# A change to a kernel

A Trainium2 kernel in raw Bass. Each change is traced through the code before it is run; then its result is given, and at the end why.

## The inputs

From the reference program:

~~~python
D_MODEL = 1024
BATCH = 1
SEQ = 512
DEPTH = 1
EXPAND = 2
D_MIX = EXPAND * D_MODEL
HEAD_DIM = 64
D_SSM = D_MIX // 2
D_ATT = D_MIX - D_SSM
H_SSM = D_SSM // HEAD_DIM
H_ATT = D_ATT // HEAD_DIM
SSM_GROUPS = 2
SSM_HPG = H_SSM // SSM_GROUPS
D_STATE = 128
CONV_K = 4
CONV_DIM = D_SSM + 2 * SSM_GROUPS * D_STATE
SSD_CHUNK = 128
DT_MIN = 0.001
DT_MAX = 0.1
ATT_BLOCK = 128
N_EXPERT_GROUPS = 4
EXPERTS_PER_GROUP = 8
N_EXPERTS = N_EXPERT_GROUPS * EXPERTS_PER_GROUP
D_EXPERT = D_MODEL // 4
TOP_K_IN_GROUP = 2
EPS = 1e-6
OFF_Z = 0
OFF_XBC = OFF_Z + D_SSM
OFF_DT = OFF_XBC + CONV_DIM
OFF_Q = OFF_DT + H_SSM
OFF_K = OFF_Q + D_ATT
OFF_V = OFF_K + D_ATT
OFF_F = OFF_V + D_ATT
IN_COLS = OFF_F + H_ATT
kernel_name = "hybrid_ssd_fox_hmoe"
_drawn_inputs = setup_inputs
def setup_inputs(seed: int = 0) -> dict:
    key = jax.random.key(seed)
    ks = jax.random.split(key, 24)
    f32 = jnp.float32
    nrm = lambda k, shp, sc: (jax.random.normal(k, shp, f32) * sc).astype(f32)
    gain = lambda k, shp: 1.0 + 0.05 * jax.random.normal(k, shp, f32)
    dt0 = jnp.exp(jax.random.uniform(ks[5], (DEPTH, H_SSM), f32, np.log(DT_MIN), np.log(DT_MAX)))
    return {
        "x": jax.random.normal(ks[0], (BATCH, SEQ, D_MODEL), f32),
        "norm_mix_w": gain(ks[1], (DEPTH, D_MODEL)),
        "w_in": nrm(ks[2], (DEPTH, D_MODEL, IN_COLS), D_MODEL ** -0.5),
        "conv_w": nrm(ks[3], (DEPTH, CONV_K, CONV_DIM), CONV_K ** -0.5),
        "conv_b": nrm(ks[4], (DEPTH, CONV_DIM), 0.01),
        "dt_bias": dt0 + jnp.log(-jnp.expm1(-dt0)),
        "a_log": jnp.log(jax.random.uniform(ks[6], (DEPTH, H_SSM), f32, 1.0, 16.0)),
        "d_skip": gain(ks[7], (DEPTH, H_SSM)),
        "ssm_norm_w": gain(ks[8], (DEPTH, D_SSM)),
        "q_norm_w": gain(ks[9], (DEPTH, HEAD_DIM)),
        "k_norm_w": gain(ks[10], (DEPTH, HEAD_DIM)),
        "fox_f_bias": 3.0 + 0.5 * jax.random.normal(ks[11], (DEPTH, H_ATT), f32),
        "att_out_norm_w": gain(ks[12], (DEPTH, D_ATT)),
        "w_out": nrm(ks[13], (DEPTH, D_MIX, D_MODEL), D_MIX ** -0.5),
        "norm_ffn_w": gain(ks[14], (DEPTH, D_MODEL)),
        "w_router_group": nrm(ks[15], (DEPTH, D_MODEL, N_EXPERT_GROUPS), D_MODEL ** -0.5),
        "b_router_group": nrm(ks[16], (DEPTH, N_EXPERT_GROUPS), 0.01),
        "w_router_expert": nrm(ks[17], (DEPTH, D_MODEL, N_EXPERTS), D_MODEL ** -0.5),
        "b_router_expert": nrm(ks[18], (DEPTH, N_EXPERTS), 0.01),
        "w_expert_gate": nrm(ks[19], (DEPTH, N_EXPERTS, D_MODEL, D_EXPERT), D_MODEL ** -0.5),
        "w_expert_up": nrm(ks[20], (DEPTH, N_EXPERTS, D_MODEL, D_EXPERT), D_MODEL ** -0.5),
        "w_expert_down": nrm(ks[21], (DEPTH, N_EXPERTS, D_EXPERT, D_MODEL), D_EXPERT ** -0.5),
    }
def setup_inputs(seed=0):
    import zlib
    import numpy as np
    out = dict(_drawn_inputs(seed))
    spreads = {}
    factors = {'conv_b': 4.764, 'b_router_group': 7.827, 'b_router_expert': 6.448}
    for name, (base, spread) in spreads.items():
        noise = np.random.default_rng([zlib.crc32(name.encode()), seed]).standard_normal(out[name].shape)
        drawn = base * np.exp(spread * noise) if base else spread * noise
        out[name] = __import__('jax').numpy.asarray(drawn.astype(out[name].dtype))
    for name, factor in factors.items():
        out[name] = (out[name] * factor).astype(out[name].dtype)
    return out
~~~

## The kernel

This version passes the check below. Parts that the changes do not touch are left out, as marked.

~~~python
from contextlib import ExitStack
import concourse.bass as bass
from concourse import mybir
ALU = mybir.AluOpType
ACT = mybir.ActivationFunctionType
AX = mybir.AxisListType.X
F32 = mybir.dt.float32
F32R = mybir.dt.float32r
BF16 = mybir.dt.bfloat16
I32 = mybir.dt.int32
P = 128
D = 1024
T = 512
TC = T // P
KC = D // P
H = 16
HD = 64
# ... lines 18 to 27 left out
DE = 256
EPS = 1e-6
MASKED = -1e30
CAP = 64
NPAIR = NE // 2
TURN = 8
ROUNDS = T // CAP + 1
NGU, NDN = 3, 4
AHEAD = 12
NO_ROW = 4 * T
BLK = 512
# ... lines 39 to 48 left out
T_X, T_QK, T_SY, T_P, T_END = 8, 18, 34, 42, 106
# ... lines 50 to 56 left out
def hybrid_layer(nc, x, norm_mix_w, w_in, conv_w, conv_b, dt_bias, a_log, d_skip, ssm_norm_w, q_norm_w, k_norm_w,
                 fox_f_bias, att_out_norm_w, w_out, norm_ffn_w, w_router_group, b_router_group, w_router_expert,
                 b_router_expert, w_expert_gate, w_expert_up, w_expert_down, out):
    x, out, w_in, w_out = x[0], out[0], w_in[0], w_out[0]
    x2_dram = nc.dram_tensor("x2_rows", [T, D], F32).ap()
    slots_dram = nc.dram_tensor("slots", [ROUNDS * CAP * NE, 4], I32).ap()
    slots_by_pos = slots_dram.rearrange("(s e) w -> s (e w)", e=NE)
    with ExitStack() as ctx:
# ... lines 65 to 76 left out
        def sem(name):
            if name not in sems:
                sems[name] = ctx.enter_context(nc.semaphore(name))
            return sems[name]
        m = {}
        m.update(overlay("region_w", 52,
                         [("raw", [P, RAW, BLK], F32), ("wh", [P, HL, BLK], F32R), ("wl", [P, HL, BLK], F32R)],
                         [("dn1", [P, 2, 2, D], F32), ("gu1", [P, 2, 2, KC, DE], F32)]))
        m.update(overlay("region_qk", 48,
                         [("xin", [P, TC, D], F32), ("hTf", [P, KC, T], F32), ("xTh", [P, KC, T], F32R)],
                         [("qT", [P, KC, T], F32), ("kT", [P, KC, T], F32), ("X", [P, TC, D], F32)],
                         [("gu0", [P, 2, 2, KC, DE], F32), ("dn0", [P, 2, 2, D], F32)]))
        m.update(overlay("region_h", 16, [("hTh", [P, KC, T], F32R)], [("ayTh", [P, KC, T], F32R)],
                         [("xg", [P, 2, D], F32), ("xgT", [P, 2, KC, P], F32)]))
        m.update(overlay("region_s", 51,
# ... lines 92 to 94 left out
                         [("pad_s", [P, 28 * 256], F32), ("dec", [P, 2, BLK], F32), ("M", [P, 2, BLK], F32), ("Xs", [P, DS], F32),
                          ("Hst", [P, DS], F32), ("y", [P, DS], F32), ("yo", [P, BLK], F32), ("cbs", [P, 256], F32)],
                         [("pad_y", [P, 16 * 256], F32), ("syTh", [P, KC, T], F32R), ("syTl", [P, KC, T], F32R)],
                         [("ayTl", [P, KC, T], F32R)],
                         [("gu2", [P, 2, 2, KC, DE], F32), ("dn2", [P, 2, 2, D], F32)]))
        m.update(overlay("region_t", 14,
                         [("sq", [P, BLK], F32), ("qn", [P, 2, BLK], F32), ("slot_init", [P, 512], I32),
# ... lines 102 to 105 left out
                         [("x2T", [P, 2, KC, P], F32), ("lg", [P, TC, NG + NE], F32), ("pick_tok01", [P, 2, 2, CAP], F32)],
                         [("pick_tok23", [P, 2, 2, CAP], F32), ("pad_k", [P, 256], F32), ("pick", [P, 2 * TC, CAP], F32),
# ... lines 108 to 110 left out
                         [("sg", [P, DE], F32), ("hid", [P, DE], F32), ("hidT", [P, 2, DE], F32), ("yrow", [P, 2, D], F32),
# ... lines 112 to 115 left out
        ident, tri, stri, ones = (sb(n, [P, P]) for n in ("ident", "tri", "stri", "ones"))
# ... lines 117 to 127 left out
        sp, lf, cum, tot, ncum, ecum, dte, etot = (m[n] for n in ("sp", "lf", "cum", "tot", "ncum", "ecum", "dte", "etot"))
# ... lines 129 to 136 left out
        iota = sb("iota", [P, CAP])
# ... lines 138 to 153 left out
        ps = [ctx.enter_context(nc.psum_tensor(f"bank{i}", [P, 512], F32)) for i in range(8)]
# ... lines 155 to 170 left out
        def slot_source(i):
            kind, j = BLOCKS[i // KC]
            k = i % KC
            if kind in ("so", "ao"):
                r = (DS if kind == "ao" else 0) + k * P
                return w_out[r:r + P, j * BLK:(j + 1) * BLK]
            c = {"xbc": OFF_XBC, "z": OFF_Z, "q": OFF_Q, "k": OFF_K, "v": OFF_V}[kind] + j * BLK
            return w_in[k * P:(k + 1) * P, c:c + BLK]
        def pass_bank(n):
            return ps[7] if n == 2 else ps[n % 2]
        def pass_read(eng, n):
            if n < N_XBC:
                eng.wait_ge(sem("z_silu"), n - N_Z + 1)
            elif n < N_QK:
                eng.wait_ge(sem("up_copied"), n - N_XBC + 1)
            elif n < N_V:
                eng.wait_ge(sem("qk_scaled"), n - N_QK + 1)
            elif n < N_SO:
                eng.wait_ge(sem("v_copied"), n - N_V + 1)
            else:
                eng.wait_ge(sem("residual_added"), n - N_SO + 1)
        def slot_read(eng, i):
            b, k = divmod(i, KC)
            if k < KC - 1:
                eng.wait_ge(sem("slot_used"), b * (KC - 1) + k + 1)
            else:
                eng.wait_ge(sem("pass_done"), 4 * b + 4)
# ... lines 198 to 201 left out
        def low_made(eng, what, i):
            by = low_engine(what, i)
            eng.wait_ge(sem(f"{what}_low_{by}"), sum(low_engine(what, k) == by for k in range(i + 1)))
        def low_part(eng, what, i, low, full, high):
            eng.wait_ge(sem(what + "_high"), i + 1)
            eng.tensor_tensor(low, full, high.bitcast(F32), ALU.subtract).then_inc(sem(f"{what}_low_{low_engine(what, i)}"), 1)
        def weight_low(eng, i):
            low_part(eng, "w", i, wl[:, i % HL, :], raw[:, i % RAW, :], wh[:, i % HL, :])
        def chunk_cols(c, half):
            return slice(half * KC // 2, (half + 1) * KC // 2), slice(c * P, (c + 1) * P)
        def chunk_banks(c):
            return (ps[2], ps[3]) if c % 2 == 0 else (ps[5], ps[6])
        def output_low(eng, k):
            low_part(eng, "yT", k, m["syTl"][:, k, :], yTf[:, k % 2, :], m["syTh"][:, k, :])
# ... lines 216 to 228 left out
        def t_read(eng, i):
            if i < T_X:
                eng.wait_ge(sem("x_mixed"), 2 * TC)
            elif i < T_QK:
                eng.wait_ge(sem("x_rows"), i - T_X + 1)
            elif i < T_SY:
                eng.wait_ge(sem("qkT_stored"), i - T_QK + 1)
            elif i < T_P:
                eng.wait_ge(sem("yT_scaled"), i - T_SY + 1)
            else:
                pt_stored(eng, i - T_P)
        def x2T_stored(eng, n):
            eng.wait_ge(sem("x2T_front"), n)
            eng.wait_ge(sem("x2T_back"), n)
        def pt_stored(eng, v):
            eng.wait_ge(sem("pt_stored_act" if v % 2 == 0 else "pt_stored_dve"), v // 2 + 1)
# ... lines 245 to 248 left out
        def rank_columns(c):
            return ps[6][:, 0:NE] if c == TC - 1 else ps[7][:, c * NE:(c + 1) * NE]
        def pick_tok(c):
            return m["pick_tok01" if c < 2 else "pick_tok23"][:, c % 2]
        def square_sink(c):
            first = HL - 2 if c == TC - 1 else 0
            return wl[:, first:first + 2, :].rearrange("p s d -> p (s d)")
        def load_weight_slot(sp, i):
            if i >= RAW:
                low_made(sp, "w", i - RAW)
# ... lines 259 to 269 stand in the diff
                eng.wait_ge(sem(f"dn_in{p % NDN}"), 32 * (p // NDN + 1))
                return m[f"dn{p % NDN}"]
            b = r4 % 2
            eng.wait_ge(sem(f"dn_in{b}"), (p - b) * 16 + 32 * (len(range(b, NPAIR, NDN)) + 1 - NPAIR // 2))
            return m[f"dn{b}"]
        def load_gate_up(sp, p, b, wrap=False, parts=(0, 1, 2, 3)):
            e = p % NPAIR if wrap else p
            for half in range(2):
                for which, w in ((0, w_expert_gate), (1, w_expert_up)):
                    if 2 * half + which not in parts:
# ... lines 280 to 293 stand in the diff
                src = w_expert_down[0][bass.ds(e + half * NPAIR, 1)].rearrange("e (p k) n -> p (e k n)", p=P)
                sp.dma_start(m[f"dn{b}"][:, half, :, :].rearrange("p k n -> p (k n)"), src).then_inc(sem(f"dn_in{b}"), 16)
        def more_experts(eng, expert):
            eng.wait_ge(sem("most_known"), 1)
            over_cap = eng.value_load(most_i[0:1, 0:1])
            with eng.If(over_cap > CAP):
                with eng.Fori(NPAIR // 4, ROUNDS * NPAIR // 4) as it:
                    for r in range(4):
                        expert(it * 4 + r, r)
        block = ctx.enter_context(nc.Block())
        @block.sync
        def _(sp):
# ... lines 306 to 355 left out
            load_down(sp, 2, 2)
            load_gate_up(sp, 2, 2, parts=(2, 3))
# ... lines 358 to 360 left out
            load_down(sp, 1, 1)
            def last_slots_used(k):
                sp.wait_ge(sem("slot_used"), (NSLOT // KC - 1) * (KC - 1) + k + 1)
            for c in range(TC):
                if c == TC - 1:
                    sp.wait_ge(sem("f_squared"), TC - 1)
                    last_slots_used(1)
                    load_gate_up(sp, 1, 1, parts=(2,))
                    last_slots_used(3)
                    load_gate_up(sp, 1, 1, parts=(0,))
                    last_slots_used(5)
                    load_gate_up(sp, 1, 1, parts=(3,))
# ... lines 373 to 376 left out
            load_gate_up(sp, 1, 1, parts=(1,))
            load_gate_up(sp, 2, 2, parts=(0, 1))
            sp.wait_ge(sem("xg_in0"), 16)
            sp.wait_ge(sem("x2_out"), 16 * TC)
            sp.wait_ge(sem("out_stored"), 16 * TC)
            sp.wait_ge(sem("f_squared"), TC)
            sp.wait_ge(sem("x2_transposed"), 2 * TC)
            load_down(sp, 3, 3)
            sp.wait_ge(sem("gate_up_done"), 1)
            load_gate_up(sp, 3, 0)
# ... lines 387 to 399 stand in the diff
                sp.wait_ge(sem("gate_up_done"), NPAIR)
                sp.wait_ge(sem("down_done"), NPAIR)
                with sp.Fori(NPAIR // 2, ROUNDS * NPAIR // 2) as it:
                    for b in range(2):
                        sp.wait_ge(sem("gate_up_done"), it * 2 + (b - 1))
                        load_gate_up(sp, it * 2 + b, b, True)
                        sp.wait_ge(sem("down_done"), it * 2 + (b - 1))
                        load_down(sp, it * 2 + b, b, True)
                for j in range(2):
# ... lines 409 to 413 left out
        def _(pool):
            count = [0]
            def step():
                count[0] += 1
                return count[0]
            def lows(first, end):
                for i in range(first, end):
                    if low_engine("w", i) == "pool":
                        weight_low(pool, i)
# ... lines 423 to 437 stand in the diff
            pool.wait_ge(sem("pool_seq"), step())
            pool.memset(mask_att[:], 0.0).then_inc(sem("pool_seq"), 1)
            pool.wait_ge(sem("pool_seq"), step())
            pool.affine_select(out=mask_ssd[:], in_=mask_ssd[:], compare_op=ALU.is_ge, fill=MASKED, base=0,
                               pattern=[[1, P]], channel_multiplier=-1).then_inc(sem("pool_seq"), 1)
            pool.wait_ge(sem("pool_seq"), step())
            pool.affine_select(out=mask_att[:], in_=mask_att[:], compare_op=ALU.is_ge, fill=MASKED, base=0,
                               pattern=[[-1, P]], channel_multiplier=1).then_inc(sem("pool_seq"), 1)
            pool.wait_ge(sem("pool_seq"), step())
            pool.memset(hsel[:], 0.0).then_inc(sem("pool_seq"), 1)
            pool.wait_ge(sem("pool_seq"), step())
            for part in range(3):
                last = pool.affine_select(out=hsel[:], in_=hsel[:], compare_op=ALU.not_equal, fill=1.0, base=-32 * part,
                                          pattern=[[-1, 32]], channel_multiplier=1)
# ... lines 452 to 458 stand in the diff
            pool.iota(tok[:], [[P, TC]], base=0, channel_multiplier=1, allow_small_or_imprecise_dtypes=True)\
                .then_inc(sem("pool_seq"), 1)
            pool.wait_ge(sem("pool_seq"), step())
            for k in range(2):
                pool.tensor_scalar(tok_off[:, k, :], tok[:], float(-NO_ROW), None, ALU.add).then_inc(sem("pool_seq"), 1)
                pool.wait_ge(sem("pool_seq"), step())
                for field in (0, 1):
                    pool.tensor_copy(pay[:, k, :, field], tok[:]).then_inc(sem("pool_seq"), 1)
                    pool.wait_ge(sem("pool_seq"), step())
# ... lines 468 to 473 left out
            pool.dma_start(slots_dram[T * NE:].rearrange("(p s) w -> p (s w)", p=P), init[:, 0:CAP * NE * 4 // P]).then_inc(sem("slots_cleared"), 16)
# ... lines 475 to 508 left out
            pool.tensor_tensor(wr[:], wr[:], over(cvec[:, CV_FFN:CV_FFN + KC], P, KC, NG + NE), ALU.mult).then_inc(sem("wr_scaled"), 1)
            for n in range(N_SO, N_AO):
                for k in range(KC):
                    for s in attention_steps(n, k):
                        if s and s % TC == 0:
                            sum_squares(s // TC - 1)
                    for i in slot_after(n, k):
                        if low_engine("w", i) == "pool":
                            weight_low(pool, i)
                    if n == N_AO - 1 and k == 0:
# ... lines 519 to 525 stand in the diff
                pool.wait_ge(sem("pool_seq"), step())
            flat12 = E12[:].rearrange("p k c e -> p (k c) e")
            pool.wait_ge(sem("occupied"), TC)
            pool.tensor_tensor(vals[:, :, 1, :], flat12, over(pay[:, :, :, 3].bitcast(F32).rearrange("p k c -> p (k c)"), P, 2 * TC, NE),
                               ALU.mult).then_inc(sem("vals_pool"), 1)
            pool.wait_ge(sem("x2_out"), 16 * TC)
            def slots_to_dram():
                pool.wait_ge(sem("slots_cleared"), 32)
                pool.wait_ge(sem("payload_ready"), 1)
                for k in range(2):
# ... lines 536 to 540 left out
            def held(n):
                pool.wait_ge(sem("pool_seq"), n + count[0])
                pool.tensor_tensor(spare[0:1, 0:1], ones[0:1, 0:1], ones[0:1, 0:1], ALU.mult).then_inc(sem("pool_seq"), 1)
# ... lines 544 to 559 left out
            def gather_more(p, r4, n, row):
                j, e = r4 % 2, p % NPAIR
# ... lines 562 to 566 left out
                for half in range(2):
                    pool.dma_start(slot[half * CAP:(half + 1) * CAP, r4, :],
                                   slots_by_pos[bass.ds(row, CAP), bass.ds((e + half * NPAIR) * 4, 4)])\
# ... lines 570 to 572 left out
                pool.indirect_dma_start(out=m["xg"][:, j, :], out_offset=None, in_=x2_dram[:, :],
                                        in_offset=bass.IndirectOffsetOnAxis(ap=slot[:, r4, 0:1], axis=0),
                                        bounds_check=T - 1, oob_is_err=False)\
                    .then_inc(sem(f"xg_in{j}"), 16)
            def scatter_more(p, r4, n):
                j = r4 % 2
# ... lines 579 to 582 left out
                pool.indirect_dma_start(out=out[:, :], out_offset=bass.IndirectOffsetOnAxis(ap=slot[:, r4, 1:2], axis=0),
# ... lines 584 to 597 left out
            with pool.If(over_cap > CAP):
                slots_to_dram()
                with pool.Fori(NPAIR // 4, ROUNDS * NPAIR // 4) as it:
                    for r4 in (0, 2):
                        for j in range(2):
                            gather_more(it * 4 + (r4 + j), r4 + j, it * 12 + (3 * r4 + 2 * j - 3 * NPAIR), (it // (NPAIR // 4)) * CAP)
                        for j in range(2):
                            scatter_more(it * 4 + (r4 + j), r4 + j, it * 12 + (3 * r4 + 4 + j - 3 * NPAIR))
# ... lines 606 to 608 left out
        def _(act):
# ... lines 610 to 652 left out
            for n in range(N_Z, N_XBC):
# ... lines 654 to 657 left out
                act.activation(zs[:, i % 4, (i // 4) * BLK:(i // 4 + 1) * BLK], pass_bank(n)[:], ACT.Silu, scale=rx[:, i % 4:i % 4 + 1])\
# ... lines 659 to 703 left out
            def qk_store(i):
# ... lines 705 to 707 left out
                src = tbank(T_QK + i)[:].rearrange("p (r t) -> p r t", r=4)
                act.activation(dst, src, ACT.Copy, scale=qkw[:] if i < 8 else 1.0).then_inc(sem("qkT_stored"), 1)
# ... lines 710 to 769 left out
            for i in range(8):
# ... lines 771 to 775 left out
                act.activation(V[:, i % 4, (i // 4) * BLK:(i // 4 + 1) * BLK], ps[n % 2][:], ACT.Copy).then_inc(sem("v_copied"), 1)
# ... lines 777 to 801 left out
            load_down(act, 0, 0)
# ... lines 803 to 822 left out
                    x2T_store(c)
            act.wait_ge(sem("router_exponents"), 1)
            act.activation(gex[:], gex[:], ACT.Exp).then_inc(sem("router_exps"), 1)
            act.wait_ge(sem("router_exponents"), 2)
            act.activation(e2, e2, ACT.Exp).then_inc(sem("router_exps"), 1)
            def tokens_copy(p, j):
                act.wait_ge(sem("xg_transposed"), p + 1)
                if not isinstance(p, int) or p >= 2:
                    act.wait_ge(sem("gate_up_done"), p - 1)
                for k in range(4):
# ... lines 833 to 839 stand in the diff
            def rows_scale(p, j, gates):
                act.wait_ge(sem("down_done"), p + 1)
                if not isinstance(p, int) or p >= 2:
                    act.wait_ge(sem(f"rows_out{j}"), (p - j) * 8)
                act.activation(m["yrow"][:, j, 0:BLK], ps[6][:], ACT.Copy, scale=gates).then_inc(sem("y_scaled_act"), 1)
            def expert_more(p, r4):
                tokens_copy(p, r4 % 2)
                gate(p, r4 % 2, slot[:, r4, 3:4].bitcast(F32))
                rows_scale(p, r4 % 2, slot[:, r4, 2:3].bitcast(F32))
# ... lines 849 to 851 left out
            tokens_copy(1, 1)
            for p in range(NPAIR):
                if p < AHEAD:
                    gate(p + 1, (p + 1) % 2, slot_scale[:, 1, p + 1:p + 2])
                if p < NPAIR - 2:
                    tokens_copy(p + 2, p % 2)
                rows_scale(p, p % 2, slot_scale[:, 0, p:p + 1])
                if AHEAD <= p < NPAIR - 1:
                    gate(p + 1, (p + 1) % 2, slot_scale[:, 1, p + 1:p + 2])
# ... lines 861 to 867 stand in the diff
                pe.wait_ge(sem(f"x_in{c}"), 16)
                if c >= 2:
                    pe.wait_ge(sem("xT_low"), 2 * c - 2)
                for k in range(KC):
                    last = pe.transpose(chunk_banks(c)[k // 4][:, k % 4 * P:(k % 4 + 1) * P], xin[:, c, k * P:(k + 1) * P], ident[:])
# ... lines 873 to 879 stand in the diff
                last.then_inc(sem("rstd_rows"), 1)
            def step_sums():
                pe.wait_ge(sem("wdtf_in"), 16 * 2)
                for k in range(KC):
                    pe.wait_ge(sem("hT_scaled"), k + 1)
                    for half in range(2):
                        last = pe.matmul(ps[5][half * HD:half * HD + 32, 0:T // 2], wdtf[:, k, :],
                                         hTf[:, k, half * T // 2:(half + 1) * T // 2], start=(k == 0), stop=(k == KC - 1))
                last.then_inc(sem("dtf_done"), 1)
# ... lines 889 to 895 left out
            def pass_tile(n, k):
# ... lines 897 to 913 left out
                if kind == "xbc":
                    f = slice(j * P, (j + 1) * P)
                    last = three(ps[n % 2][:], wh[:, s, f], wl[:, s, f], hTh[:, k, :], hTl[:, k, :], k == 0, k == KC - 1)
                else:
                    t = slice(j * P, (j + 1) * P)
# ... lines 919 to 926 left out
            def x_transpose(f):
                pe.wait_ge(sem("x_silu"), f + 1)
                t_read(pe, T_X + f - 2)
                src = xs[:, f % 2, :] if f < 8 else BC[:, f - 8, :]
                for c in range(TC):
                    last = pe.transpose(tbank(T_X + f)[:, c * P:(c + 1) * P], src[:, c * P:(c + 1) * P], ident[:])
                last.then_inc(sem("x_transposed"), 1)
            def small_sums():
                pe.wait_ge(sem("dtf_copied"), 2)
                for c in range(TC):
                    at = slice(c // 2 * HD, c // 2 * HD + 32)
                    last = pe.transpose(ps[6 + c // 2][:, c % 2 * 32:(c % 2 + 1) * 32], dtfT[at, c % 2 * P:(c % 2 + 1) * P],
                                        ident[at, at])
# ... lines 940 to 953 stand in the diff
            chunk_transpose(0)
            chunk_transpose(1)
            for n in range(N_QK):
                for k in range(KC):
                    pass_tile(n, k)
                    if n == 1 and k == KC // 2 - 1:
                        chunk_transpose(3)
                    if n == 2 and k == KC // 2 - 1:
                        rstd_rows()
# ... lines 963 to 984 left out
            def diag(c, w):
# ... lines 986 to 992 left out
                for h in range(4 * w, 4 * w + 4):
                    at = (h % 8) * HD
                    n = P if h % 8 < 7 else HD
                    last = pe.matmul(ps[7][:, at:at + n], M[:, w % 2, (h % 4) * P:(h % 4 + 1) * P], X[:, c, h * HD:h * HD + n],
# ... lines 997 to 1007 left out
            def y_off(c, g):
# ... lines 1009 to 1013 left out
                pe.matmul(ps[4][:], BC[:, 2 + g, c * P:(c + 1) * P], Hst[:, g * BLK:(g + 1) * BLK], start=True, stop=True)\
                    .then_inc(sem("y_off_done"), 1)
            def state(c, g):
# ... lines 1017 to 1024 left out
                pe.matmul(ps[4 if g == 0 else 7][:], Btm[:, c, g * P:(g + 1) * P], Xs[:, g * BLK:(g + 1) * BLK],
# ... lines 1026 to 1071 left out
            def scores(step):
                pair = (2 * step, 2 * step + 1)
                for v in pair:
# ... lines 1075 to 1077 left out
                    r = slice((h % 2) * HD, (h % 2 + 1) * HD)
                    pe.matmul(ps[4 + v % 3][:, 0:n], qT[r, hp, qb * P:(qb + 1) * P], kT[r, hp, 0:n], start=True, stop=False)
                for v in pair:
# ... lines 1081 to 1083 left out
                    pe.matmul(s[:, qb * P:n], ident_b[:], mask_att[:], start=False, stop=True, skip_group_check=True)\
# ... lines 1085 to 1135 left out
                if c % 2:
                    pe.wait_ge(sem("occupied"), c // 2 + 1)
                for k in range(KC):
                    if k == KC // 2:
                        pe.wait_ge(sem("x2T_back"), c + 1)
                    last = pe.matmul(logit_bank(c)[:, 0:NG + NE], x2T[:, c % 2, k, :], wr[:, k, :],
                                     start=(k == 0), stop=(k == KC - 1))
                last.then_inc(sem("logits_done"), 1)
            def ranks(c):
                pe.wait_ge(sem("occupied"), c + 1)
# ... lines 1146 to 1152 stand in the diff
                for later in range(c + 1, TC - 1):
                    last = pe.matmul(rank_columns(later), ones[:], occ[:, c, :], start=False, stop=False, skip_group_check=True)
                last.then_inc(sem("ranks_done"), 1)
            def last_rank_from(c):
                if c == 0:
                    pe.matmul(rank_columns(TC - 1), ones[:], turn[:], start=True, stop=False, skip_group_check=True)
                pe.matmul(rank_columns(TC - 1), ones[:], occ[:, c, :], start=False, stop=False, skip_group_check=True)
            def slot_tokens(c):
                pe.wait_ge(sem("picked"), c + 1)
                for k in range(2):
                    for half in range(2):
                        last = pe.matmul(ps[5][half * CAP:(half + 1) * CAP, 0:NPAIR], pick_tok(c)[:, k, :],
                                         E12[:, k, c, half * NPAIR:(half + 1) * NPAIR], start=(c == 0 and k == 0), stop=(c == TC - 1 and k == 1))
                return last
            for n in range(N_AO, N_END):
# ... lines 1168 to 1180 left out
                if n == N_AO:
                    pe.wait_ge(sem("ay_summed"), NHP)
                    for c in range(TC):
                        last = pe.matmul(ps[4][:, c:c + 1], ysum[:, c * P:(c + 1) * P], ones[:, 0:1], start=True, stop=True)
# ... lines 1185 to 1196 left out
            pe.matmul(ps[6][:, 2 * NE:3 * NE], ones[:], turn[:], start=True, stop=False)
            for c in range(TC):
                last = pe.matmul(ps[6][:, 2 * NE:3 * NE], ones[:], occ[:, c, :], start=False, stop=(c == TC - 1))
# ... lines 1200 to 1202 left out
            for i in range(2 * TC):
                for half in range(2):
                    last = pe.matmul(ps[0][half * CAP:(half + 1) * CAP, 0:2 * NPAIR].rearrange("p (w e) -> p w e", w=2), pick[:, i, :],
                                     vals[:, i, :, half * NPAIR:(half + 1) * NPAIR], start=(i == 0), stop=(i == 2 * TC - 1))
            last.then_inc(sem("slots_done"), 1)
            def tokens_transpose(p, j):
                pe.wait_ge(sem(f"xg_in{j}"), (p - j) * 8 + 16)
                if not isinstance(p, int) or p >= 1:
                    pe.wait_ge(sem("xgT_act"), p)
                    pe.wait_ge(sem("xgT_dve"), p)
                rows = m["xg"][:, j, :].rearrange("t (p k) -> t k p", k=KC)
                for k in range(KC):
                    last = pe.transpose(ps[2 + k // 4][:, (k % 4) * P:(k % 4 + 1) * P], rows[:, k, :], ident[:])
                last.then_inc(sem("xg_transposed"), 1)
            def gate_up(p, r4):
                j = r4 % 2
                pe.wait_ge(sem("xgT_act"), p + 1)
                pe.wait_ge(sem("xgT_dve"), p + 1)
# ... lines 1221 to 1229 stand in the diff
                                         gu[:, half, :, k, :], start=(k == 0), stop=(k == KC - 1))
                last.then_inc(sem("gate_up_done"), 1)
            def hid_transpose(p):
                pe.wait_ge(sem("hid_done"), p + 1)
                if not isinstance(p, int) or p >= 1:
                    pe.wait_ge(sem("hidT_stored"), p)
                for q in range(2):
                    last = pe.transpose(ps[4][:, q * P:(q + 1) * P], m["hid"][:].rearrange("t (p q) -> t q p", q=2)[:, q, :], ident[:])
                last.then_inc(sem("hid_transposed"), 1)
# ... lines 1239 to 1255 stand in the diff
                gate_up(p, r4)
                hid_transpose(p)
                down(p, r4)
            tokens_transpose(0, 0)
            gate_up(0, 0)
            tokens_transpose(1, 1)
            for p in range(NPAIR):
                if p < AHEAD:
                    gate_up(p + 1, p + 1)
                hid_transpose(p)
# ... lines 1266 to 1268 left out
                if AHEAD <= p < NPAIR - 1:
# ... lines 1270 to 1272 left out
        def _(dve):
# ... lines 1274 to 1295 left out
            def chunk_low(c):
                for half in range(2):
                    dve.wait_ge(sem("xT_high"), 2 * c + half + 1)
                    for r in range(KC // 2):
                        k, t = half * KC // 2 + r, slice(c * P, (c + 1) * P)
# ... lines 1301 to 1331 left out
            for half in range(2):
                at = slice(half * HD, half * HD + 32)
                dve.tensor_copy(dtfT[at, :], ps[5][at, 0:T // 2]).then_inc(sem("dtf_copied"), 1)
# ... lines 1335 to 1445 left out
            def m_product(c, w):
# ... lines 1447 to 1452 left out
                for h in range(4 * w, 4 * w + 4):
                    q = slice((h % 4) * P, (h % 4 + 1) * P)
# ... lines 1455 to 1457 left out
            def y_add(c, g):
                cols = slice(g * BLK, (g + 1) * BLK)
                dve.wait_ge(sem("diag_done"), 4 * c + 2 * g + 2)
                dve.wait_ge(sem("y_skip"), c + 1)
                dve.tensor_tensor(y[:, cols], y[:, cols], ps[7][:], ALU.add).then_inc(sem("y_diag"), 1)
                dve.wait_ge(sem("y_diag"), 2 * c + g + 1)
                if c:
# ... lines 1465 to 1468 left out
                    dve.tensor_tensor(y[:, cols], y[:, cols], yo[:], ALU.add).then_inc(sem("y_whole"), 1)
                else:
                    dve.tensor_copy(y[:, cols], y[:, cols]).then_inc(sem("y_whole"), 1)
            def state_keep(c, g):
                cols = slice(g * BLK, (g + 1) * BLK)
                if c:
                    dve.wait_ge(sem("y_off_done"), 2 * (c - 1) + g + 1)
                    dve.tensor_tensor(heads(Hst[:, cols]), heads(Hst[:, cols]), over(etot[:, c, 8 * g:8 * g + 8], P, 8, HD), ALU.mult)\
# ... lines 1477 to 1479 left out
                bank = ps[4 if g == 0 else 7][:]
                if c:
                    dve.tensor_tensor(Hst[:, cols], Hst[:, cols], bank, ALU.add).then_inc(sem("state_kept"), 1)
                else:
                    dve.tensor_copy(Hst[:, cols], bank).then_inc(sem("state_kept"), 1)
# ... lines 1485 to 1508 left out
            def add_residual(i):
# ... lines 1510 to 1512 left out
                dst = zs[:, i % 4, (i // 4 % 2) * BLK:(i // 4 % 2 + 1) * BLK]
# ... lines 1514 to 1519 left out
            def p_scale(at):
                pair = slice(2 * at, 2 * at + 2)
                dve.wait_ge(sem("p_exp"), 2 * at + 2)
                dve.reciprocal(rinv[:, pair], rsum[:, pair]).then_inc(sem("dve_seq"), 1)
                dve.wait_ge(sem("dve_seq"), step())
                for v in (2 * at, 2 * at + 1):
# ... lines 1526 to 1582 left out
            def first_max(vals, top, at, key, n):
                done(dve.tensor_reduce(top, vals, AX, ALU.max))
                done(dve.scalar_tensor_tensor(out=key, in0=vals, scalar=top, in1=desc[:, 0:n], op0=ALU.is_ge, op1=ALU.mult))
                done(dve.tensor_reduce(at, key, AX, ALU.max))
            def route_group(c):
                at = slice(c, c + 1)
                dve.wait_ge(sem("logits_done"), c + 1)
                dve.wait_ge(sem("f_rstd"), c + 1)
                done(dve.scalar_tensor_tensor(out=lg[:, c, :], in0=logit_bank(c)[:, 0:NG + NE], scalar=rf[:, at],
                                              in1=rbias[:], op0=ALU.mult, op1=ALU.add))
                first_max(lg[:, c, 0:NG], gm[:, at], gi[:, at], goh[:, c, :], NG)
                done(dve.tensor_scalar(goh[:, c, :], desc[:, 0:NG], gi[:, at], MASKED, ALU.not_equal, ALU.mult))
                done(dve.tensor_tensor(t12[:, 0, c, :].rearrange("p (g e) -> p g e", g=NG), lg[:, c, NG:].rearrange("p (g e) -> p g e", g=NG),
                                       over(goh[:, c, :], P, NG, NEG), ALU.add))
            def route_first(c):
                at = slice(c, c + 1)
                first_max(t12[:, 0, c, :], m1[:, at], i1[:, at], t12[:, 1, c, :], NE)
                done(dve.tensor_scalar(E12[:, 0, c, :], desc[:], i1[:, at], None, ALU.is_equal))
            def route_second(c):
                at = slice(c, c + 1)
                done(dve.scalar_tensor_tensor(out=t12[:, 0, c, :], in0=E12[:, 0, c, :], scalar=MASKED, in1=t12[:, 0, c, :],
                                              op0=ALU.mult, op1=ALU.add))
                first_max(t12[:, 0, c, :], m2[:, at], i2[:, at], t12[:, 1, c, :], NE)
                done(dve.tensor_scalar(E12[:, 1, c, :], desc[:], i2[:, at], None, ALU.is_equal))
# ... lines 1607 to 1651 left out
            done(dve.tensor_tensor(pick[:], iota[:].unsqueeze(1).broadcast_to([P, 2 * TC, CAP]),
                                   over(place[:].rearrange("p k c -> p (k c)"), P, 2 * TC, CAP), ALU.is_equal))
            dve.wait_ge(sem("slots_done"), 1)
            dve.tensor_scalar(slot_rows[:], ps[5][:, 0:NPAIR], float(NO_ROW), None, ALU.add).then_inc(sem("rows_known"), 1)
            for k, at in ((0, i1), (1, i2)):
                dve.tensor_scalar(eid[:, k, :], at, -1.0, float(NE), ALU.mult, ALU.add).then_inc(sem("dve_seq"), 1)
# ... lines 1658 to 1672 left out
            dve.wait_ge(sem("ranks_done"), TC + 1)
            dve.tensor_reduce(most[:], ps[6][:, 2 * NE:3 * NE], AX, ALU.max).then_inc(sem("dve_seq"), 1)
            dve.wait_ge(sem("dve_seq"), step())
            dve.tensor_copy(most_i[:], most[:]).then_inc(sem("most_known"), 1)
            dve.wait_ge(sem("scales_in_slots"), 1)
            def tokens_copy(p, j):
                dve.wait_ge(sem("xg_transposed"), p + 1)
                if not isinstance(p, int) or p >= 2:
                    dve.wait_ge(sem("gate_up_done"), p - 1)
                dve.tensor_tensor(m["xgT"][:, j, 4:8, :], ps[3][:].rearrange("p (k t) -> p k t", k=4), over(wpk[:, 4:8], P, 4, P), ALU.mult)\
# ... lines 1683 to 1691 stand in the diff
                if not isinstance(p, int) or p >= 2:
                    dve.wait_ge(sem("down_done"), p - 1)
                dve.tensor_copy(m["hidT"][:, j, :], ps[4][:, 0:DE]).then_inc(sem("hidT_stored"), 1)
            def rows_scale(p, j, gates):
                dve.wait_ge(sem("down_done"), p + 1)
                if not isinstance(p, int) or p >= 2:
                    dve.wait_ge(sem(f"rows_out{j}"), (p - j) * 8)
                dve.tensor_scalar(m["yrow"][:, j, BLK:], ps[7][:], gates, None, ALU.mult).then_inc(sem("y_scaled_dve"), 1)
            def expert_more(p, r4):
                tokens_copy(p, r4 % 2)
                gated(p, r4 % 2, slot[:, r4, 3:4].bitcast(F32))
                hidT_store(p, r4 % 2)
                rows_scale(p, r4 % 2, slot[:, r4, 2:3].bitcast(F32))
# ... lines 1705 to 1707 left out
            for p in range(NPAIR):
                hidT_store(p, p % 2)
                if p < AHEAD:
# ... lines 1711 to 1714 left out
                if AHEAD <= p < NPAIR - 1:
                    gated(p + 1, (p + 1) % 2, slot_scale[:, 1, p + 1:p + 2])
            more_experts(dve, expert_more)
_INS = ["x", "norm_mix_w", "w_in", "conv_w", "conv_b", "dt_bias", "a_log", "d_skip", "ssm_norm_w", "q_norm_w", "k_norm_w",
        "fox_f_bias", "att_out_norm_w", "w_out", "norm_ffn_w", "w_router_group", "b_router_group", "w_router_expert",
        "b_router_expert", "w_expert_gate", "w_expert_up", "w_expert_down"]
# ... lines 1721 to 1735 left out
~~~

## The check

Each version is built for the chip and then run in the instruction-level simulator with its race detector on. The run must end, and the outputs must be finite and agree with the reference within bounds. A version can fail by a data race, a semaphore race, a deadlock, NaN or inf, wrong values, a read of memory that it has not written, or a refusal by the build. The simulator fills memory that was never written with NaN and refuses most reads of bytes that still belong to an earlier tile.

## Change 1, to the kernel above

~~~diff
--- before.py
+++ after.py
@@ -259,11 +259,11 @@
             sp.dma_start(raw[:, i % RAW, :], slot_source(i)).then_inc(sem(f"raw_in{i % RAW}"), 16)
         def gate_up_in(eng, p, r4):
             if isinstance(p, int):
-                if p < NPAIR - 1:
+                if p <= AHEAD:
                     eng.wait_ge(sem(f"gu_in{p % NGU}"), 64 * (p // NGU + 1))
                 return m[f"gu{p % NGU}"]
             b = r4 % 2
-            eng.wait_ge(sem(f"gu_in{b}"), (p - b) * 32 + 64 * (len(range(b, NPAIR - 1, NGU)) + 1 - NPAIR // 2))
+            eng.wait_ge(sem(f"gu_in{b}"), (p - b) * 32 + 64 * (len(range(b, AHEAD + 1, NGU)) + 1 - NPAIR // 2) + 32)
             return m[f"gu{b}"]
         def down_in(eng, p, r4):
             if isinstance(p, int):
@@ -280,14 +280,22 @@
                         continue
                     src = w[0][bass.ds(e + half * NPAIR, 1)].rearrange("e (p k) f -> p (e k f)", p=P)
                     sp.dma_start(m[f"gu{b}"][:, half, which, :, :].rearrange("p k f -> p (k f)"), src).then_inc(sem(f"gu_in{b}"), 16)
-        def load_last_gate_up(sp):
+        def late_up_parts(p):
+            return 2 if p == NPAIR - 1 else 1
+        def load_late_gate_up(sp, p):
+            for which, w in ((0, w_expert_gate), (1, w_expert_up)):
+                parts = late_up_parts(p) if which else 1
+                for part in range(parts):
+                    rows = slice(part * KC // parts, (part + 1) * KC // parts)
+                    for half in range(2):
+                        src = w[0][p + half * NPAIR].rearrange("(p k) f -> p k f", p=P)[:, rows, :]
+                        sp.dma_start(m[f"gu{p % NGU}"][:, half, which, rows, :], src).then_inc(sem(f"late_up_in{p}_{part}" if which else f"gu_in{p % NGU}"), 16)
+        def load_last_down(sp):
             p = NPAIR - 1
-            for part in range(2):
-                rows = slice(part * KC // 2, (part + 1) * KC // 2)
+            for q in range(2):
                 for half in range(2):
-                    for which, w in ((0, w_expert_gate), (1, w_expert_up)):
-                        src = w[0][p + half * NPAIR].rearrange("(p k) f -> p k f", p=P)[:, rows, :]
-                        sp.dma_start(m[f"gu{p % NGU}"][:, half, which, rows, :], src).then_inc(sem(f"gu_last{part}"), 16)
+                    src = w_expert_down[0][p + half * NPAIR].rearrange("(p k) n -> p k n", p=P)[:, q, :]
+                    sp.dma_start(m[f"dn{p % NDN}"][:, half, q, :], src).then_inc(sem("last_down_in" if q else f"dn_in{p % NDN}"), 16)
         def load_down(sp, p, b, wrap=False):
             e = p % NPAIR if wrap else p
             for half in range(2):
@@ -387,13 +395,16 @@
             for p in range(4, NPAIR + 1):
                 if p > 4:
                     sp.wait_ge(sem("down_done"), p - NDN)
-                    load_down(sp, p - 1, (p - 1) % NDN)
+                    if p < NPAIR:
+                        load_down(sp, p - 1, (p - 1) % NDN)
+                    else:
+                        load_last_down(sp)
                 if p < NPAIR:
                     sp.wait_ge(sem("gate_up_done"), p - NGU + 1)
-                if p < NPAIR - 1:
+                if p <= AHEAD:
                     load_gate_up(sp, p, p % NGU)
                 elif p < NPAIR:
-                    load_last_gate_up(sp)
+                    load_late_gate_up(sp, p)
             sp.wait_ge(sem("most_known"), 1)
             over_cap = sp.value_load(most_i[0:1, 0:1])
             with sp.If(over_cap > CAP):
@@ -423,15 +434,14 @@
             pool.memset(ident[:], 0.0).then_inc(sem("pool_seq"), 1)
             pool.wait_ge(sem("pool_seq"), step())
             pool.affine_select(out=ident[:], in_=ident[:], compare_op=ALU.not_equal, fill=1.0, base=0,
-                               pattern=[[-1, P]], channel_multiplier=1).then_inc(sem("const_ident"), 1)
-            pool.memset(ones[:], 1.0).then_inc(sem("const_ones"), 1)
+                               pattern=[[-1, P]], channel_multiplier=1).then_inc(sem("consts"), 1)
+            pool.memset(ones[:], 1.0).then_inc(sem("consts"), 1)
             lows(0, HL)
-            pool.wait_ge(sem("const_ident"), 1)
-            pool.wait_ge(sem("const_ones"), 1)
+            pool.wait_ge(sem("consts"), 2)
             pool.affine_select(out=tri[:], in_=ones[:], compare_op=ALU.is_ge, fill=0.0, base=0,
-                               pattern=[[1, P]], channel_multiplier=-1).then_inc(sem("const_masks"), 1)
+                               pattern=[[1, P]], channel_multiplier=-1).then_inc(sem("consts"), 1)
             pool.affine_select(out=stri[:], in_=ones[:], compare_op=ALU.is_gt, fill=0.0, base=0,
-                               pattern=[[1, P]], channel_multiplier=-1).then_inc(sem("const_masks"), 1)
+                               pattern=[[1, P]], channel_multiplier=-1).then_inc(sem("consts"), 1)
             pool.tensor_copy(ident_b[:], ident[:]).then_inc(sem("pool_seq"), 1)
             pool.wait_ge(sem("pool_seq"), step())
             pool.memset(mask_ssd[:], 0.0).then_inc(sem("pool_seq"), 1)
@@ -452,7 +462,7 @@
                 if part < 2:
                     last.then_inc(sem("pool_seq"), 1)
                     pool.wait_ge(sem("pool_seq"), step())
-            last.then_inc(sem("const_masks"), 1)
+            last.then_inc(sem("consts"), 1)
             pool.iota(iota[:], [[1, CAP]], base=0, channel_multiplier=0, allow_small_or_imprecise_dtypes=True)\
                 .then_inc(sem("pool_seq"), 1)
             pool.wait_ge(sem("pool_seq"), step())
@@ -519,7 +529,7 @@
                         sum_squares(NHP - 1)
             lows(KC * 13 + HL, NSLOT)
             pool.tensor_scalar(turn[:].rearrange("p (r v) -> p r v", v=TURN), iota[:, 0:TURN].unsqueeze(1).broadcast_to([P, NE // TURN, TURN]),
-                               1.0 / P, None, ALU.mult).then_inc(sem("turn_set"), 1)
+                               1.0 / P, None, ALU.mult).then_inc(sem("consts"), 1)
             pool.wait_ge(sem("f_rstd"), TC)
             for k in range(2):
                 pool.tensor_copy(pay[:, k, :, 3].bitcast(F32), rf[:]).then_inc(sem("pool_seq"), 1)
@@ -833,7 +843,10 @@
                     last = act.activation(m["xgT"][:, j, k, :], ps[2][:, k * P:(k + 1) * P], ACT.Copy, scale=wpk[:, k:k + 1])
                 last.then_inc(sem("xgT_act"), 1)
             def gate(p, j, rms):
-                act.wait_ge(sem("gate_up_done"), p + 1)
+                if isinstance(p, int) and p > AHEAD:
+                    act.wait_ge(sem("late_gate_done"), p - AHEAD)
+                else:
+                    act.wait_ge(sem("gate_up_done"), p + 1)
                 if not isinstance(p, int) or p >= 1:
                     act.wait_ge(sem("hid_done"), p)
                 act.activation(m["sg"][:], ps[j][:, 0:DE], ACT.Silu, scale=rms).then_inc(sem("gate_silu"), 1)
@@ -861,7 +874,7 @@
             more_experts(act, expert_more)
         @block.tensor
         def _(pe):
-            pe.wait_ge(sem("const_ident"), 1)
+            pe.wait_ge(sem("consts"), 1)
             pe.wait_ge(sem("vec_in"), 16)
             pe.transpose(ps[7][:, 0:KC], vecs[0:KC, :], ident[0:KC, 0:KC]).then_inc(sem("cvec_done"), 1)
             def chunk_transpose(c):
@@ -873,7 +886,7 @@
                     if k % 4 == 3:
                         last.then_inc(sem("x_turned"), 1)
             def rstd_rows():
-                pe.wait_ge(sem("const_ones"), 1)
+                pe.wait_ge(sem("consts"), 2)
                 for c in range(TC):
                     pe.wait_ge(sem("rstd_diag"), c + 1)
                     last = pe.matmul(ps[4][:, c * P:(c + 1) * P], ones[:], m["sq"][:, c * P:(c + 1) * P], start=True, stop=True)
@@ -940,14 +953,14 @@
                 last.then_inc(sem("dtf_rows"), 1)
             def small_cums():
                 pe.wait_ge(sem("logs_known"), 1)
-                pe.wait_ge(sem("const_masks"), 2)
-                pe.wait_ge(sem("const_ones"), 1)
+                pe.wait_ge(sem("consts"), 4)
+                pe.wait_ge(sem("consts"), 2)
                 flat = lf[:].rearrange("p c h -> p (c h)")
                 pe.matmul(ps[7][:, 0:P], tri[:], flat, start=True, stop=True)
                 pe.matmul(ps[7][:, P:2 * P], ones[:], flat, start=True, stop=True).then_inc(sem("cums_done"), 1)
             def small_rows():
                 pe.wait_ge(sem("parts_known"), 1)
-                pe.wait_ge(sem("const_masks"), 3)
+                pe.wait_ge(sem("consts"), 5)
                 for c in range(TC):
                     last = pe.transpose(ps[5][0:96, :].bitcast(BF16)[:, c * P:(c + 1) * P], cb3[:, c, :], ident_b[:])
                 last.then_inc(sem("crow_done"), 1)
@@ -1146,7 +1159,7 @@
                 if 0 < c < TC - 1:
                     pe.wait_ge(sem("placed"), c)
                 if c == 0:
-                    pe.wait_ge(sem("turn_set"), 1)
+                    pe.wait_ge(sem("consts"), 6)
                     for later in range(TC - 1):
                         pe.matmul(rank_columns(later), ones[:], turn[:], start=(later == 0), stop=False, skip_group_check=True)
                 last = pe.matmul(rank_columns(c), stri[:], occ[:, c, :], start=False, stop=True, skip_group_check=True)
@@ -1221,9 +1234,22 @@
                 if not isinstance(p, int) or p >= 2:
                     pe.wait_ge(sem("hid_done"), p - 1)
                 gu = gate_up_in(pe, p, r4)
+                if isinstance(p, int) and p > AHEAD:
+                    for which in range(2):
+                        bank = ps[5] if which else ps[j]
+                        parts = late_up_parts(p) if which else 1
+                        for k in range(KC):
+                            if k * parts % KC == 0:
+                                if which:
+                                    pe.wait_ge(sem(f"late_up_in{p}_{k * parts // KC}"), 32)
+                                else:
+                                    pe.wait_ge(sem(f"gu_in{p % NGU}"), 64 * (p // NGU) + 32)
+                            for half in range(2):
+                                r = slice(half * CAP, (half + 1) * CAP)
+                                last = pe.matmul(bank[r, 0:DE], m["xgT"][:, j, k, r], gu[:, half, which, k, :], start=(k == 0), stop=(k == KC - 1))
+                        last.then_inc(sem("gate_up_done" if which else "late_gate_done"), 1)
+                    return
                 for k in range(KC):
-                    if isinstance(p, int) and p == NPAIR - 1 and k % (KC // 2) == 0:
-                        pe.wait_ge(sem(f"gu_last{2 * k // KC}"), 64)
                     for half in range(2):
                         r = slice(half * CAP, (half + 1) * CAP)
                         last = pe.matmul(ps[j][r, :].rearrange("p (w f) -> p w f", w=2), m["xgT"][:, j, k, r],
@@ -1239,17 +1265,22 @@
             def down(p, r4):
                 j = r4 % 2
                 pe.wait_ge(sem("hidT_stored"), p + 1)
-                dn = down_in(pe, p, r4)
+                final = isinstance(p, int) and p == NPAIR - 1
+                dn = m[f"dn{p % NDN}"] if final else down_in(pe, p, r4)
                 if not isinstance(p, int) or p >= 1:
                     pe.wait_ge(sem("y_scaled_act"), p)
                     pe.wait_ge(sem("y_scaled_dve"), p)
-                for nb in range(2):
-                    for q in range(2):
-                        for half in range(2):
-                            r = slice(half * CAP, (half + 1) * CAP)
-                            at = q * P + half * CAP
-                            last = pe.matmul(ps[6 + nb][r, :], m["hidT"][:, j, at:at + CAP], dn[:, half, q, nb * BLK:(nb + 1) * BLK],
-                                             start=(q == 0), stop=(q == 1))
+                for nb, q in ((0, 0), (1, 0), (0, 1), (1, 1)) if final else ((0, 0), (0, 1), (1, 0), (1, 1)):
+                    if final and nb == 0:
+                        if q:
+                            pe.wait_ge(sem("last_down_in"), 32)
+                        else:
+                            down_in(pe, p, r4)
+                    for half in range(2):
+                        r = slice(half * CAP, (half + 1) * CAP)
+                        at = q * P + half * CAP
+                        last = pe.matmul(ps[6 + nb][r, :], m["hidT"][:, j, at:at + CAP], dn[:, half, q, nb * BLK:(nb + 1) * BLK],
+                                         start=(q == 0), stop=(q == 1))
                 last.then_inc(sem("down_done"), 1)
             def expert_more(p, r4):
                 tokens_transpose(p, r4 % 2)
@@ -1683,9 +1714,12 @@
                     .then_inc(sem("xgT_dve"), 1)
             def gated(p, j, rms):
                 dve.wait_ge(sem("gate_silu"), p + 1)
+                late = isinstance(p, int) and p > AHEAD
+                if late:
+                    dve.wait_ge(sem("gate_up_done"), p + 1)
                 if not isinstance(p, int) or p >= 1:
                     dve.wait_ge(sem("hid_transposed"), p)
-                dve.scalar_tensor_tensor(out=m["hid"][:], in0=ps[j][:, DE:], scalar=rms, in1=m["sg"][:], op0=ALU.mult, op1=ALU.mult)\
+                dve.scalar_tensor_tensor(out=m["hid"][:], in0=ps[5][:, 0:DE] if late else ps[j][:, DE:], scalar=rms, in1=m["sg"][:], op0=ALU.mult, op1=ALU.mult)\
                     .then_inc(sem("hid_done"), 1)
             def hidT_store(p, j):
                 dve.wait_ge(sem("hid_transposed"), p + 1)
~~~

### Trace

1. Hunks in order.
 - `gate_up_in`: the printed wait now covers `p <= AHEAD`. The overflow formula changes to `range(b, AHEAD + 1, NGU)` plus 32.
 - `load_late_gate_up`: gate halves signal `gu_in{p % NGU}`, up halves signal `late_up_in{p}_{part}`. `load_last_down`: q=0 signals `dn_in3`, q=1 signals `last_down_in`.
 - SP loop: pairs 13, 14 and 15 use the late load, and pair 15's down weights use `load_last_down`.
 - Pool and PE: `const_ident`, `const_ones`, `const_masks` and `turn_set` merge into `consts`.
 - ACT `gate`: waits `late_gate_done` for p > 12.
 - PE `gate_up`: for p > 12 the gate goes to `ps[j]`, the up product to `ps[5][:, 0:DE]`.
 - PE `down`: for p = 15 the order is (0,0), (1,0), (0,1), (1,1).
 - DVE `gated`: late pairs wait `gate_up_done` and read `ps[5]`.

2. Counts on `gu_in`, with NPAIR = 16 (the 32 experts halved) and NGU = 3. Buffer 0 receives pairs 0, 3, 6, 9, 12: 5 × 64 = 320, then 15's gate adds 32, giving 352. PE waits `64 * (p // NGU) + 32` = 320 + 32 = 352. Buffer 1 receives 1, 4, 7, 10: 256, and 13 waits 256 + 32 = 288. Buffer 2 receives 2, 5, 8, 11: 256, and 14 waits 288. Pair 12 waits 64 × 5 = 320. All are the full totals at that moment.

3. Could a later DMA fill an earlier wait's count? Pair 15's gate is issued after `gate_up_done` ≥ 15 − 3 + 1 = 13, which is after `gate_up(12)` consumed its 320. Pair 13 waits ≥ 11, so `gate_up(10)`, the last reader of gu1, has ended; pair 14 waits ≥ 12 for `gate_up(11)`. Neither the bytes nor the counts overlap.

4. Overflow waits. For b=0, p=16: 16·32 + 64·(5+1−8) + 32 = 512 − 128 + 32 = 416. The stream holds 352 + 64 = 416. For b=1, p=17: 512 + 64·(4+1−8) + 32 = 352, against 288 + 64 = 352. Each further two pairs add 64 on both sides. The new `+ 32` accounts for the late gate halves.

5. Up semaphores. Parts are 1 for 13 and 14, 2 for 15. Each part has two half DMAs of 16, so 32. PE tests `k * parts % KC == 0`: parts 1 gives k=0 only, parts 2 gives k=0 and k=4, with indices 0 and 1. The rows loaded are 0:4 and 4:8, matching. Gate rows are 0:8 under a single wait. Every byte of gu read has a full-count wait before it; the Trainium skill's DMA page says that only the full increment means the data has landed.

6. Is `ps[5]` free? Its earlier reader in the printed tail is DVE's `slot_rows` from `ps[5][:, 0:NPAIR]`. It precedes all `gated` work on DVE, and PE waits on `hid_done` from those. The printed expert code uses banks 0/1 (gate/up), 2/3, 4, 6/7, never 5. The old tenant is gone.

7. `ps[5]` is a single bank, while `gate_up(p)` waits only `hid_done` ≥ p − 1. For p = 14 that is 13, which covers `gated(0..12)` but not `gated(13)`, the reader of `ps[5]`. Does something stronger stand in front? In the PE loop, late gate_ups come under `if AHEAD <= p < NPAIR - 1`, after `hid_transpose(p)`, which waits `hid_done` ≥ p + 1. At loop p = 13 that is 14, so `gated(13)` has completed before `gate_up(14)` starts; at p = 14 it is 15. The hazard is closed by `hid_transpose`, not by `gate_up`'s own wait.

8. ACT reads `ps[j][:, 0:DE]` while PE writes the up product. These are banks 0/1 and 5, so there is no bank conflict. `late_gate_done` reaches 1, 2, 3 for pairs 13, 14, 15, and the wait is `p - AHEAD` = 1, 2, 3. Bank j is rewritten two pairs later, after `gated` of the earlier pair, which itself waited for `gate_silu`. DVE's `gated(13)` waits `gate_up_done` ≥ 14, incremented only at the end of the up loop (one per pair), so SP, `tokens_copy` and this wait keep their meaning. Reading one PSUM tensor and one SBUF tensor is legal for VectorE.

9. Accumulation. In each bank the halves lie on partitions 0–63 and 64–127, separate quadrants, each with its own start at k=0. By the PSUM page of the Trainium skill, groups in different quadrants of one bank are independent. Only 256 columns are written and only those are read. The old up columns in `ps[j]` are not read for late pairs.

10. Last down. `dn_in3` gets pairs 3, 7, 11: 96, plus q=0's 32 = 128; `down_in` waits 32·(15 // 4 + 1) = 128. `last_down_in` waits 32. The load comes after `down_done` ≥ 12, so `down(11)` is finished with dn3. Order (0,0), (1,0), (0,1), (1,1): q=0 is awaited before the first, q=1 before the third. Banks 6 and 7 hold one open group per quadrant, and `last` is the final matmul. Shapes: source `[P, D]` into `dn[:, half, q, :]`, equal.

11. Deadlock? SP at 13 needs `gate_up_done` 11 and `down_done` 9, both earlier work. ACT's `gate(13)` follows `rows_scale(12)`, PE's late gate waits only DMA and `hid_done`, and DVE waits for PE's up, which needs no ACT step of the same pair. The middle PE lines 1266–1268 and 1270–1272 are left out; no cycle appears in what is printed.

12. `consts`: increments in Pool order are ident 1, ones 2, tri 3, stri 4, hsel 5, turn 6. PE waits 1, 2, 4, 2, 5, 6. Could ones' memset satisfy the wait for ident? Both are Pool instructions. The skill says Pool cores may run ahead individually, but an instruction completes only when all eight cores are done, and each core takes its share in order; so ident completes no later than ones. All six increments have one issuing engine. Partial counts on `w_low_pool` rest on the same single-engine order. Waits on the old names in unseen lines cannot be judged.

13. Semaphores: six names go (`gu_last0/1`, three const names, `turn_set`), seven come (`consts`, four `late_up_in`, `late_gate_done`, `last_down_in`): one more. The total is not visible.

14. Weighing: no fault was found. The riskiest access is the single-buffered `ps[5]`, closed by `pe.wait_ge(sem("hid_done"), p + 1)` in `hid_transpose`. Remaining doubts are the merged `consts` waits under the detector and the semaphore total. A pass is forecast.

Verdict before the run: it passes the check (chance of passing: 83 in 100).

### Result

The version passed the check. It also gave the right result on a Trainium2 chip.

## Why change 1 passed

A near version failed with a data race:

~~~text
PsumBankConflict: PSUM bank conflict (core 0): Activation READ(bank1) and the earlier PE WRITE(bank1) both use PSUM bank 1, partitions 0-31, and nothing orders them: the earlier instruction is PE instruction #2968 and engine Activation is only synchronized with PE instructions through #2957.
Prior Instruction I-6416 :  PE Matmult out=[dt.float32@bank1_set+256:[[512, 64], [1, 256]]] in=[dt.float32@s_gu1_set+3328:[[8192, 128], [1, 256]], dt.float32@s_xgT_set+1664:[[2048, 128], [1, 64]]] start_tensor_calc=False stop_tensor_calc=False tile_size=(128, 64) tile_position=(0, 0) 
[cut]
~~~

From that version to this one:

~~~diff
--- before.py
+++ after.py
@@ -1237,5 +1237,5 @@
                 if isinstance(p, int) and p > AHEAD:
                     for which in range(2):
-                        cols = slice(which * DE, (which + 1) * DE)
+                        bank = ps[5] if which else ps[j]
                         parts = late_up_parts(p) if which else 1
                         for k in range(KC):
@@ -1247,6 +1247,5 @@
                             for half in range(2):
                                 r = slice(half * CAP, (half + 1) * CAP)
-                                last = pe.matmul(ps[j][r, cols], m["xgT"][:, j, k, r], gu[:, half, which, k, :],
-                                                 start=(which == 0 and k == 0), stop=(k == KC - 1), skip_group_check=True)
+                                last = pe.matmul(bank[r, 0:DE], m["xgT"][:, j, k, r], gu[:, half, which, k, :], start=(k == 0), stop=(k == KC - 1))
                         last.then_inc(sem("gate_up_done" if which else "late_gate_done"), 1)
                     return
@@ -1716,9 +1715,10 @@
             def gated(p, j, rms):
                 dve.wait_ge(sem("gate_silu"), p + 1)
-                if isinstance(p, int) and p > AHEAD:
+                late = isinstance(p, int) and p > AHEAD
+                if late:
                     dve.wait_ge(sem("gate_up_done"), p + 1)
                 if not isinstance(p, int) or p >= 1:
                     dve.wait_ge(sem("hid_transposed"), p)
-                dve.scalar_tensor_tensor(out=m["hid"][:], in0=ps[j][:, DE:], scalar=rms, in1=m["sg"][:], op0=ALU.mult, op1=ALU.mult)\
+                dve.scalar_tensor_tensor(out=m["hid"][:], in0=ps[5][:, 0:DE] if late else ps[j][:, DE:], scalar=rms, in1=m["sg"][:], op0=ALU.mult, op1=ALU.mult)\
                     .then_inc(sem("hid_done"), 1)
             def hidT_store(p, j):
~~~

The place most easily broken is the early start of ACT's `gate` for pairs 13 to 15. It now waits `late_gate_done`, which fires while PE still has that pair's up product to write. The bank choice keeps it right: `bank = ps[5] if which else ps[j]`. ACT reads `ps[j][:, 0:DE]` while PE writes `ps[5]`, and DVE reads `ps[5][:, 0:DE]` only after `gate_up_done` ≥ p + 1.

The near version wrote both products to `ps[j][r, cols]`. Its message shows ACT reading bank 1 against a PE matmul at `bank1_set+256`, the up columns, with weights from `s_gu1_set`: likely pair 13, for which p % 2 = 1 and p % NGU = 1. ACT was synchronized only through an earlier PE instruction. The columns were disjoint, but the conflict is per bank and partitions. The PSUM page states the same rule: two engines on one bank and quadrant collide even at disjoint columns.

Sharing one `ps[5]` among the three late pairs holds because `hid_transpose(p)` waits `hid_done` ≥ p + 1 before `gate_up(p + 1)`.

The trace in hindsight. The forecast was right. Step 8 decided it: banks 0/1 for the gate, 5 for up. Step 7 closes the reuse of `ps[5]` with the correct `hid_done` counts of 14 and 15.

Recounted, the `gu_in` totals 352 and 288, the overflow values 416 and 352, and the 128 on `dn_in3` stand.

Step 12's list "PE waits 1, 2, 4, 2, 5, 6" gives the thresholds correctly, in the printed order of the functions.

Step 11 is false in "PE's late gate waits only DMA and `hid_done`" and in "which needs no ACT step of the same pair": `gate_up` also waits `xgT_act` and `xgT_dve` ≥ p + 1, and `xgT_act` is raised by ACT's `tokens_copy` of that same pair. The slip does no harm on ACT's side, because ACT issues `tokens_copy(p + 2)` in loop p, ahead of that pair's `gate`: the copy for pair 13 stands in loop 11, before `rows_scale(12)` and `gate(13)`.

Steps 11 and 12 rested partly on left-out lines, and step 13 left the semaphore total open. The pass settles that the build accepted the total, that no old-name wait blocks the run, and that the checker accepts the merged `consts` waits.

To carry over. When a consumer is released after the first part of a PSUM result while TensorE still writes the rest, check that the rest goes to another bank or quadrant, since disjoint columns do not suffice; then check that the new bank's last reader is awaited before its next write.
